# A change to a kernel

A Trainium2 kernel in raw Bass. Each change is traced through the code before it is run; then its result is given, and at the end why.

## The inputs

From the reference program:

~~~python
D_MODEL = 1024
BATCH = 1
SEQ = 256
DEPTH = 2
DEC_BATCH = 8
DEC_SEQ = 8
PAST_LEN = 256
PAGE_SIZE = 128
N_A_LAYERS = DEPTH // 2
N_B_LAYERS = DEPTH - N_A_LAYERS
A_HEADS = 8
A_DV = D_MODEL // A_HEADS
A_DK = A_DV // 2
A_HK = A_HEADS * A_DK
A_HV = A_HEADS * A_DV
A_PROJ = 2 * A_HK + 2 * A_HV + 2 * A_HEADS
MLSTM_CHUNK = 64
B_HEADS = 8
B_HD = D_MODEL // B_HEADS
B_HW = B_HEADS * B_HD
MOBA_BLOCK = 256
MOBA_TOPK = 3
PROMPT_Q_BLOCK = 16
D_FF = 2816
EPS = 1e-6
kernel_name = "yoco_mlstm_moba_macaron_step"
F32 = jnp.float32
_drawn_inputs = setup_inputs
def setup_inputs(seed: int = 0) -> dict:
    key = jax.random.key(seed)
    ks = jax.random.split(key, 24)
    n_pages = PAST_LEN // PAGE_SIZE
    n_pool = (DEC_BATCH * n_pages * 5) // 4
    nrm = jax.random.normal
    x_prompt = nrm(ks[0], (BATCH, SEQ, D_MODEL), F32)
    x_sample = nrm(ks[1], (DEC_BATCH, DEC_SEQ, D_MODEL), F32)
    state_c = 0.1 * nrm(ks[2], (N_A_LAYERS, DEC_BATCH, A_HEADS, A_DK, A_DV), F32)
    state_n = 0.1 * nrm(ks[3], (N_A_LAYERS, DEC_BATCH, A_HEADS, A_DK), F32)
    state_m = 0.5 * nrm(ks[4], (N_A_LAYERS, DEC_BATCH, A_HEADS), F32)
    cache_k = nrm(ks[5], (n_pool, PAGE_SIZE, B_HEADS, B_HD), F32)
    cache_v = nrm(ks[6], (n_pool, PAGE_SIZE, B_HEADS, B_HD), F32)
    page_table = jax.random.permutation(ks[7], n_pool)[:DEC_BATCH * n_pages].reshape(DEC_BATCH, n_pages).astype(jnp.int32)
    g_norm = 1.0 + 0.02 * nrm(ks[8], (DEPTH, 3, D_MODEL), F32)
    w_ffn_in = nrm(ks[9], (DEPTH, 2, D_MODEL, 2 * D_FF), F32) * D_MODEL ** -0.5
    w_ffn_out = nrm(ks[10], (DEPTH, 2, D_FF, D_MODEL), F32) * D_FF ** -0.5
    w_in_a = nrm(ks[11], (N_A_LAYERS, D_MODEL, A_PROJ), F32) * D_MODEL ** -0.5
    b_gate_a = jnp.concatenate([0.1 * nrm(ks[12], (N_A_LAYERS, A_HEADS), F32),
                                3.0 + 0.1 * nrm(ks[13], (N_A_LAYERS, A_HEADS), F32)], axis=-1)
    g_head_a = 1.0 + 0.02 * nrm(ks[14], (N_A_LAYERS, A_HV), F32)
    w_out_a = nrm(ks[15], (N_A_LAYERS, A_HV, D_MODEL), F32) * A_HV ** -0.5
    g_kv = 1.0 + 0.02 * nrm(ks[16], (D_MODEL,), F32)
    w_kv = nrm(ks[17], (D_MODEL, 2 * B_HW), F32) * D_MODEL ** -0.5
    w_q_b = nrm(ks[18], (N_B_LAYERS, D_MODEL, B_HW), F32) * D_MODEL ** -0.5
    w_out_b = nrm(ks[19], (N_B_LAYERS, B_HW, D_MODEL), F32) * B_HW ** -0.5
    g_final = 1.0 + 0.02 * nrm(ks[20], (D_MODEL,), F32)
    return {"x_prompt": x_prompt, "x_sample": x_sample, "state_c": state_c, "state_n": state_n,
            "state_m": state_m, "cache_k": cache_k, "cache_v": cache_v, "page_table": page_table,
            "g_norm": g_norm, "w_ffn_in": w_ffn_in, "w_ffn_out": w_ffn_out, "w_in_a": w_in_a,
            "b_gate_a": b_gate_a, "g_head_a": g_head_a, "w_out_a": w_out_a, "g_kv": g_kv,
            "w_kv": w_kv, "w_q_b": w_q_b, "w_out_b": w_out_b, "g_final": g_final}
def setup_inputs(seed=0):
    import zlib
    import numpy as np
    out = dict(_drawn_inputs(seed))
    spreads = {}
    factors = {'g_head_a': 5.491, 'g_kv': 8.074, 'g_final': 8.649}
    for name, (base, spread) in spreads.items():
        noise = np.random.default_rng([zlib.crc32(name.encode()), seed]).standard_normal(out[name].shape)
        drawn = base * np.exp(spread * noise) if base else spread * noise
        out[name] = __import__('jax').numpy.asarray(drawn.astype(out[name].dtype))
    for name, factor in factors.items():
        out[name] = (out[name] * factor).astype(out[name].dtype)
    return out
~~~

## The kernel

This version passes the check below. Parts that the changes do not touch are left out, as marked.

~~~python
from contextlib import ExitStack
import concourse.bass as bass
from concourse import mybir
D = 1024
KT = D // 128
TP, NB, TS = 256, 8, 8
NS = NB * TS
T = TP + NS
FF = 2816
FK = FF // 128
HALF = FK // 2
H = 8
DK, DV = 64, 128
HP = H // 2
PAST, PAGE = 256, 128
NPG = PAST // PAGE
EPS = 1e-6
BIG = 3e38
PAIR = 2 * KT * 128
OUTU = HALF * 128
RAW = 4
QKV_UNITS, O_UNITS = 8, 4
C_ID, C_ONE, C_CAP, C_ND, C_NDS, C_BM, C_LAST, C_SL = 0, 128, 256, 704, 1088, 1376, 1384, 1392
C_COLS = 1400
QB, SLOT, RB = 4, 32, 160
R_SEL, R_HALF, R_MUL, R_NEG, R_DEL, R_M0 = 0, 1024, 1280, 1600, 1920, 1928
R_COLS = 2248
P_G, P_HEAD, P_BI, P_BF = 0, 64, 72, 73
# ... lines 29 to 34 left out
        self.eng, self.sem, self.n = eng, sem, 0
# ... lines 36 to 39 left out
def trunk_program(nc, w_in, w_out, w_a, w_oa, w_kv, w_q, w_ob, w_gate, x_in, par_in, con_in, row_in,
# ... lines 41 to 46 left out
    with ctx:
        def sb(name, shape, dt=f32, where=ctx):
            return where.enter_context(nc.sbuf_tensor(name, shape, dt))
        def sem(name):
            return ctx.enter_context(nc.semaphore(name))
        raw = sb("raw", [128, RAW, PAIR])
# ... lines 53 to 55 left out
        h_hi = sb("h_hi", [128, KT, T], f32r)
        h_lo = sb("h_lo", [128, KT, T], f32r)
# ... lines 58 to 66 left out
        v_tok = sb("v_tok", [128, 3, H, DV + 1])
# ... lines 68 to 74 left out
        with ExitStack() as ov:
            with ExitStack() as own:
# ... lines 77 to 82 left out
                cols = sb("cols", [128, 3, 128], f32, own)
# ... lines 84 to 110 left out
            with ExitStack() as own:
                qa = sb("qa", [128, H, T], f32, own)
                q_spread = sb("q_spread", [128, H, 2, RB], f32, own)
                p_spread = sb("p_spread", [128, NPG, 4, 4, RB], f32, own)
                p_new = sb("p_new", [128, 4, 128], f32, own)
                ss = sb("ss", [128, 4, PAST + SLOT], f32, own)
                o_rows = sb("o_rows", [128, 4, DV], f32, own)
                st = sb("st", [128, 2, 6], f32, own)
                sst = sb("sst", [128, 3, 4], f32, own)
        npp = pmat[0:1, :]
        ident, ones = con[:, C_ID:C_ID + 128], con[:, C_ONE:C_ONE + 128]
        sel = row[:, R_SEL:R_SEL + 1024].rearrange("k (h p) -> k h p", h=H)
        bank = [ctx.enter_context(nc.psum_tensor(f"bank{i}", [128, 512], f32)) for i in range(8)]
# ... lines 124 to 129 left out
        loaded = [sem(f"raw_loaded{i}") for i in range(RAW)]
# ... lines 131 to 133 left out
        kv_used = sem("cache_unit_used")
# ... lines 135 to 200 left out
        pr_b = sem("prompt_scores_biased")
        pr_m = sem("prompt_max_done")
        pr_e = sem("prompt_exp_done")
        pr_p = sem("prompt_probs_done")
        pr_t = sem("prompt_probs_transposed")
        pr_tc = sem("prompt_probs_copied")
        pr_o = sem("prompt_outputs_done")
        pr_hi = sem("prompt_outputs_hi")
        pr_lo = sem("prompt_outputs_lo")
        sm_m = sem("sample_max_done")
        sm_e = sem("sample_exp_done")
# ... lines 212 to 218 stand in the diff
        FFN_UNITS = FK + 2 * KT
        U_FFN = [0, 0, 0, 0]
        at = 0
        U_FFN[0] = at; at += FFN_UNITS
        U_A = at; at += QKV_UNITS + O_UNITS
        U_OA = at; at += 4
        U_FFN[1] = at; at += FFN_UNITS
        U_KV = at; at += 8
        U_FFN[2] = at; at += FFN_UNITS
        U_Q = at; at += 4
        U_OB = at; at += 4
# ... lines 230 to 235 stand in the diff
        P_Q = P_KV + 8 + FK
        P_OB = P_Q + 4
        P_FFN = [0, P_OA, P_KV + 8, P_OB]
        HALVES = {1: ((10, 0),), 2: ((10, 1),), 3: ((11, 0),), 4: ((11, 1),), 5: ((12, 0),), 6: ((12, 1),),
                  7: ((13, 0), (13, 1))}
        XB = [0, 2 * KT, 3 * KT, 5 * KT]
        block = ctx.enter_context(nc.Block())
        def cached_at(r):
            c = r - U_OB if r < U_OB + 12 else r - U_OB - 2
            return c if 0 <= c < CACHE and r not in (U_OB + 12, U_OB + 13) else None
# ... lines 246 to 252 stand in the diff
            return U_OB + c if c < 12 else U_OB + c + 2
        def width(n):
            return OUTU if any(f + FK <= n < f + FFN_UNITS for f in U_FFN) else PAIR
        @block.sync
        def _(sp):
            def slot_free(r):
                before = r - RAW
                if before >= 0 and cached_at(before) is None:
                    sp.wait_ge(lo_done, unit_at(before) + 1)
                elif before >= 0:
                    sp.wait_ge(kv_used, cached_at(before) + 1)
            def load(r, src, w):
                slot_free(r)
                sp.dma_start(raw[:, r % RAW, 0:w], src).then_inc(loaded[r % RAW], 16)
            def ffn(f):
                base = raw_of(U_FFN[f])
                for k in range(RAW):
                    load(base + k, w_in[f, k], PAIR)
                    if f == 0 and k == 0:
                        for m in range(KT):
                            sp.dma_start(x[:, m, :], x_in[:, m, :]).then_inc(s_x[m], 16)
                    if f == 0 and k == 1:
                        sp.dma_start(con[:, :], con_in).then_inc(s_con, 16)
                        sp.dma_start(row[:, :], row_in).then_inc(s_con, 16)
                        sp.dma_start(wg[:, :, :], w_gate).then_inc(s_con, 16)
                        sp.dma_start(pages[:, :], pt_in).then_inc(s_pg, 16)
                with sp.Fori(0, (FK - RAW) // RAW) as i:
                    for j in range(RAW):
                        sp.wait_ge(lo_done, i * RAW + (U_FFN[f] + j + 1))
                        sp.dma_start(raw[:, (base + j) % RAW, 0:PAIR],
                                     w_in[f, bass.ds(i * RAW + (RAW + j), 1)].rearrange("a p c -> p (a c)")
                                     ).then_inc(loaded[(base + j) % RAW], 16)
                for k in range(FK - FK % RAW, FK):
# ... lines 286 to 288 left out
            sp.dma_start(par[:, :], par_in).then_inc(s_par, 16)
# ... lines 290 to 294 left out
            ffn(1)
            for k in range(8):
                load(U_KV + k, w_kv[k], PAIR)
            ffn(2)
            for k in range(4):
                load(U_Q + k, w_q[k], PAIR)
            sp.wait_ge(s_pg, 16)
# ... lines 302 to 314 stand in the diff
            for k in range(2):
                load(raw_of(U_OB + k), w_ob[k], PAIR)
            for c in range(12, CACHE):
                load_cache(c)
            for k in range(2, 4):
                load(raw_of(U_OB + k), w_ob[k], PAIR)
            ffn(3)
            for m in range(KT):
                sp.wait_ge(y_done, m + 1)
                sp.dma_start(y_out[:, m, :], x[:, m, :]).then_inc(s_y, 16)
            sp.wait_ge(s_y, 16 * KT)
            sp.wait_ge(cn_out, 16 * H)
            sp.wait_ge(cp_out_s, 16 * H)
            sp.wait_ge(s_out, 16 * 5)
        @block.tensor
        def _(pe):
# ... lines 331 to 334 left out
            def chunk(out, s, c):
                for kt in range(KT):
                    mm = chunk_part(out, s, c, kt)
                return mm
            def chunk_part(out, s, c, kt):
                w = (c * KT + kt) * 128
                return passes(out, w_hi[:, s, w:w + 128], w_lo[:, s, w:w + 128],
                              h_hi[:, kt, :], h_lo[:, kt, :], kt == 0, kt == KT - 1)
            def split_at_kt(count):
                return lambda kt: pe.wait_ge(hl_done, count + kt + 1)
            def pair_unit(n, p, n_at, p_at, h_wait=None, between=None, added=None):
# ... lines 346 to 351 left out
                if h_wait is None:
                    chunk(bank[b][:, 0:T], n_at % 2, 0)
                    chunk(bank[b + 1][:, 0:T], n_at % 2, 1).then_inc(unit_done, 1)
                else:
                    for kt in range(KT):
                        if kt == KT - 1 and between:
                            between()
                        h_wait(kt)
                        for c in range(2):
                            mm = chunk_part(bank[b + c][:, 0:T], n_at % 2, c, kt)
                    mm.then_inc(unit_done, 1)
# ... lines 363 to 376 left out
            def ffn(f, h_wait, between, behind=None):
# ... lines 378 to 386 left out
                def out_chunk(m, m_at, wait_hidden):
# ... lines 388 to 390 left out
                    for part in range(2):
                        pe.wait_ge(lo_done, m * 2 + (u + FK + part + 1))
                        s = (u + FK + part) % 2
                        for kt in range(HALF):
                            g = part * HALF + kt
                            if wait_hidden:
                                pe.wait_ge(hid_lo, FK * f + g + 1)
                            mm = passes(out, w_hi[:, s, kt * 128:kt * 128 + 128],
                                        w_lo[:, s, kt * 128:kt * 128 + 128],
                                        f_hi[:, g, :], f_lo[:, g, :], g == 0, g == FK - 1)
                        mm.then_inc(unit_done, 1)
# ... lines 402 to 407 left out
            def turn_values(p, v_unit):
                pe.wait_ge(pair_free, p + 1)
                for c in range(2):
# ... lines 411 to 414 left out
                    for t in range(3):
                        w = 128 if t < 2 else NS
                        mm = pe.transpose(bank[4 + g % 2][0:w, t * 128:t * 128 + 128],
                                          v_st[:, v_unit % 2, c, t * 128:t * 128 + w], ident)
                    mm.then_inc(tr_done, 1)
            ffn(0, split_at_kt(0), lambda: total(0))
            def gates():
                total(1)
                pe.wait_ge(wgg_done, KT)
                for kt in range(KT):
                    mm = pe.matmul(bank[7][0:40, 0:T], wg[:, kt, :], x[:, kt, :],
                                   start=(kt == 0), stop=(kt == KT - 1))
                mm.then_inc(gates_mm, 1)
            def turn_rows():
                pe.wait_ge(rows_a, 1)
                pe.wait_ge(rows_b, 4)
                for t in range(3):
                    w = 128 if t < 2 else NS
                    mm = pe.transpose(bank[6][0:w, t * 128:t * 128 + 128], rows[:, t * 128:t * 128 + w], ident)
                mm.then_inc(rows_t, 1)
                pe.wait_ge(ac_done, 2)
                for half in range(2):
                    mm = pe.matmul(bank[7][:, 0:32], row[:, R_HALF + 128 * half:R_HALF + 128 * half + 128],
                                   ac_rhs[:, half, :, :].rearrange("k a h -> k (a h)"),
                                   start=(half == 0), stop=(half == 1))
                mm.then_inc(acb_mm, 1)
            def turn_keys(t):
# ... lines 442 to 446 left out
                for hp in range(HP):
                    mm = pe.transpose(bank[6 + t % 2][0:w, hp * 128:hp * 128 + 128],
                                      kT[:, hp, t * 128:t * 128 + w], ident)
                mm.then_inc(kt_tr, 1)
# ... lines 451 to 472 left out
            def head_outputs(h):
# ... lines 474 to 496 left out
                for a in range(4):
                    mm = pe.matmul(bank[7][:, a * 128:a * 128 + 128],
                                   kwm[:, h % 2, 2 * a:2 * a + 2, :].rearrange("t b d -> t (b d)"),
                                   v_tok[0:64, 2, h, 0:DV], start=True, stop=True)
                mm.then_inc(head_o, 1)
            def head_turn(h):
# ... lines 503 to 505 left out
                for t in range(3):
                    w = 128 if t < 2 else NS
                    mm = pe.transpose(bank[3][:, t * 128:t * 128 + w], ot[0:w, t, :], ident[0:w, 0:w])
                mm.then_inc(ot_tr, 1)
# ... lines 510 to 525 left out
            units(U_A, P_A, 7, 8, h_wait=lambda kt: first_scores() if kt == KT // 2 else None)
            o_chunk(0)
            for h in range(H):
# ... lines 529 to 532 left out
                else:
# ... lines 534 to 536 left out
                    pe.matmul(bank[5][0:8, 0:8], con[0:64, C_LAST:C_LAST + 8], cols[0:64, 2, 64:72],
# ... lines 538 to 540 left out
            def gated_at_kt(kt):
                if kt == 2:
# ... lines 543 to 545 left out
                pe.wait_ge(hl_done, 2 * KT + kt + 1)
# ... lines 547 to 562 left out
            def prompt_scores(h):
                if h >= 1:
                    pe.wait_ge(pr_b, h)
# ... lines 566 to 568 left out
            def prompt_turn(h):
# ... lines 570 to 572 left out
                for i in range(3):
                    mm = pe.transpose(bank[6][:, i * 128:i * 128 + 128],
                                      pp[:, h % 2, i * 128:i * 128 + 128], ident)
                mm.then_inc(pr_t, 1)
            def prompt_outputs(h):
                pe.wait_ge(pr_tc, h + 1)
                if h >= 1:
                    pe.wait_ge(pr_lo, h)
                pe.matmul(bank[7][:, 0:256], v_tok[:, 0, h, 0:DV], pt[:, h % 2, 0:256], start=True, stop=False)
                pe.matmul(bank[7][:, 128:256], v_tok[:, 1, h, 0:DV], pt[:, h % 2, 256:384],
                          start=False, stop=True).then_inc(pr_o, 1)
            def new_scores(r):
                for k in range(QB):
# ... lines 586 to 635 stand in the diff
            pe.wait_ge(pair_free, P_Q + 4)
# ... lines 637 to 664 stand in the diff
        @block.scalar
        def _(sc):
            chain = Chain(sc, s_act)
            def split(n, n_at, r_val):
                for part in range(2):
                    split_half(n, n_at, r_val, part)
            def split_half(n, n_at, r_val, part):
                w = width(n_at) // 2
                if part == 0:
                    sc.wait_ge(loaded[raw_of(n_at) % RAW], r_val)
                    if n_at >= 2:
                        sc.wait_ge(unit_done, n - 1)
                sc.activation(w_hi[:, n_at % 2, part * w:part * w + w],
                              raw[:, raw_of(n_at) % RAW, part * w:part * w + w], ACT.Copy).then_inc(hi_done, 1)
            def split_at(n):
                if n < U_END:
                    split(n, n, loads_after(raw_of(n)))
            def update(j, m, norm, xr):
                sc.wait_ge(*xr)
                if norm is not None:
# ... lines 685 to 691 left out
            def h_split(m, norm):
                sc.activation(h_hi[:, m, :], x[:, m, :], ACT.Copy,
                              scale=par[:, P_G + KT * norm + m:P_G + KT * norm + m + 1]).then_inc(hh_done, 1)
            def root_of(j):
# ... lines 696 to 698 left out
                sc.activation(root[:, :], bank[6][:, 0:T], ACT.Sqrt, bias=epsc[:, 0:1], scale=1.0 / D
                              ).then_inc(root_done, 1)
            def hidden(f, k, k_at):
# ... lines 702 to 705 left out
                dst = f_hi[:, k, :] if isinstance(k, int) else \
                    f_hi[:, bass.ds(k, 1), :].rearrange("p a t -> p (a t)")
                sc.activation(dst, up[:, k_at % 2, :], ACT.Copy).then_inc(hid_hi, 1)
# ... lines 709 to 734 left out
            def copy_values(count):
                for c in range(2):
# ... lines 737 to 740 left out
                    sc.activation(v_tok[:, 0:2, h, 0:DV], b[:, 0:256].rearrange("p (t d) -> p t d", t=2), ACT.Copy)
                    sc.activation(v_tok[0:NS, 2, h, 0:DV], b[0:NS, 256:384], ACT.Copy).then_inc(tr_free, 1)
            def tanh(c):
                sc.wait_ge(o_kept, c + 1)
                sc.activation(og[:, c, :], og[:, c, :], ACT.Tanh, scale=0.5).then_inc(tanh_done, 1)
# ... lines 746 to 757 left out
            sc.activation(neg[:, T:384], fa[:, TP:T], ACT.Exp).then_inc(rows_b, 1)
            sc.wait_ge(mt_done, 1)
            sc.activation(rows[96:104, :], mt[:, :], ACT.Exp, scale=-1.0).then_inc(rows_b, 1)
# ... lines 761 to 771 left out
            sc.activation(cols[0:NS, 2, :], bank[6][0:NS, 256:384], ACT.Copy).then_inc(cols_done, 1)
# ... lines 773 to 780 left out
            def head_squares(h):
# ... lines 782 to 784 left out
                sc.activation(cpn[:, :], bank[2][0:DK, 0:DV], ACT.Copy).then_inc(cp_done, 1)
# ... lines 786 to 789 left out
            def head_scale(h):
# ... lines 791 to 793 left out
                for t in range(3):
                    sc.activation(ot[:, t, :], bank[6][:, t * (DV + 1):t * (DV + 1) + DV], ACT.Copy,
                                  scale=scl[:, t:t + 1]).then_inc(ot_done, 1)
            def z_split(h):
                sc.wait_ge(z_done, h + 1)
                sc.activation(h_hi[:, h, :], og[:, h, :], ACT.Copy).then_inc(hh_done, 1)
# ... lines 800 to 858 left out
            def prompt_exp(h):
# ... lines 860 to 862 left out
                for c, i in ((slice(0, 128), 0), (slice(128, 384), 1)):
                    sc.activation(pp[:, h % 2, c], pp[:, h % 2, c], ACT.Exp, bias=st[:, h % 2, i:i + 1],
                                  accum_out=st[:, h % 2, 2 + i:3 + i]).then_inc(pr_e, 1)
            def prompt_copy(h):
                sc.wait_ge(pr_t, h + 1)
                if h >= 2:
                    sc.wait_ge(pr_o, h - 1)
                sc.activation(pt[:, h % 2, :], bank[6][:, 0:384], ACT.Copy).then_inc(pr_tc, 1)
# ... lines 871 to 908 stand in the diff
                    update(5, 2 * k + c, None, (x_ready, 4 * KT + 2 * k + c + 1))
            def after_ob():
                resplit(N_B2, U_OB + 3, 5 * KT)
                square(5, 6)
                square(5, 7)
                split_at(U_FFN[3] + 1)
                root_of(5)
# ... lines 916 to 919 left out
        def _(ve):
# ... lines 921 to 924 left out
            def split_half(n, n_at, part):
                w = width(n_at) // 2
                c = slice(part * w, part * w + w)
                ve.wait_ge(hi_done, n * 2 + (part + 1))
                ins = ve.tensor_tensor(w_lo[:, n_at % 2, c], raw[:, raw_of(n_at) % RAW, c],
                                       w_hi[:, n_at % 2, c].bitcast(f32), ALU.subtract)
                if part:
                    ins.then_inc(lo_done, 1)
            def split_at(n):
                if n < U_END:
                    split(n, n)
            def h_lo_of(m, norm, count):
                ve.wait_ge(hh_done, count)
                ve.scalar_tensor_tensor(out=h_lo[:, m, :], in0=x[:, m, :],
                                        scalar=par[:, P_G + KT * norm + m:P_G + KT * norm + m + 1],
                                        in1=h_hi[:, m, :].bitcast(f32), op0=ALU.mult, op1=ALU.subtract
# ... lines 941 to 945 left out
            def scaled(f, k, k_at, p):
                b = 2 * ((P_FFN[f] + k_at) % 2)
                ve.wait_ge(unit_done, k + (U_FFN[f] + 1))
                ve.tensor_tensor(gate[:, k_at % 2, :], bank[b][:, 0:T], rms[:, :], ALU.mult).then_inc(gate_ready, 1)
                ve.tensor_tensor(up[:, k_at % 2, :], bank[b + 1][:, 0:T], rms[:, :], ALU.mult).then_inc(pair_free, 1)
            def hidden(f, k, k_at):
# ... lines 952 to 954 left out
                ve.tensor_tensor(up[:, k_at % 2, :], up[:, k_at % 2, :], act[:, k_at % 2, :], ALU.mult
# ... lines 956 to 959 left out
                else:
                    hi, lo = (t[:, bass.ds(k, 1), :].rearrange("p a t -> p (a t)") for t in (f_hi, f_lo))
                ve.tensor_tensor(lo, up[:, k_at % 2, :], hi.bitcast(f32), ALU.subtract).then_inc(hid_lo, 1)
            def add_out(f, m):
                ve.wait_ge(unit_done, U_FFN[f] + FK + 2 * m + 2)
                ve.scalar_tensor_tensor(out=x[:, m, :], in0=bank[4 + m % 2][:, 0:T], scalar=0.5,
                                        in1=x[:, m, :], op0=ALU.mult, op1=ALU.add).then_inc(x_ready, 1)
# ... lines 967 to 1006 left out
            def project(k):
                b = 2 * ((P_A + k) % 2)
                ve.wait_ge(unit_done, U_A + k + 1)
                for c in range(2):
                    src = bank[b + c][:, 0:T]
# ... lines 1012 to 1022 left out
            def keep_gate(c):
# ... lines 1024 to 1027 left out
                ve.tensor_tensor(og[:, c, :], bank[c % 2][:, 0:T], rms[:, :], ALU.mult).then_inc(o_kept, 1)
            def gate_half(c):
                ve.wait_ge(tanh_done, c + 1)
                ve.tensor_scalar(og[:, c, :], og[:, c, :], 0.5, 0.5, ALU.mult, ALU.add).then_inc(og_done, 1)
# ... lines 1032 to 1040 left out
            ve.scalar_tensor_tensor(out=fa[:, :], in0=fz[:, :], scalar=-1.0, in1=fz[:, :],
                                    op0=ALU.mult, op1=ALU.max).then_inc(abs_done, 1)
# ... lines 1043 to 1057 left out
            ve.tensor_tensor(fa[:, :], row[:, R_M0:R_M0 + T], cm[:, :], ALU.subtract).then_inc(dm_done, 1)
# ... lines 1059 to 1062 left out
            ve.tensor_tensor(g40[0:8, TP:T].rearrange(seqs, b=NB), tmp[:, TP:T].rearrange(seqs, b=NB),
                             cm[:, TP:T].rearrange(seqs, b=NB)[:, :, TS - 1:TS].to_broadcast([8, NB, TS]),
                             ALU.subtract).then_inc(aw_done, 1)
# ... lines 1066 to 1068 left out
            ve.tensor_copy(mo[:, 0:1], mt[:, TP - 1:TP]).then_inc(mo_done, 1)
# ... lines 1070 to 1096 left out
            def decay(h):
# ... lines 1098 to 1104 left out
                for half in range(2):
                    ve.tensor_tensor(
# ... lines 1107 to 1110 left out
                        ALU.mult).then_inc(qm_done, 1)
            def weights(h):
                ve.wait_ge(w_done, h + 1)
                ve.tensor_tensor(pmat[:, 0:448], bank[5][:, 0:448], dmat[:, :], ALU.mult).then_inc(p_done, 1)
            def outputs(h):
# ... lines 1116 to 1118 left out
                ve.tensor_tensor(den[:, :].unsqueeze(2), den[:, :].unsqueeze(2),
                                 o3[:, :, DV:DV + 1], ALU.max).then_inc(den_done, 1)
# ... lines 1121 to 1126 left out
                ve.scalar_tensor_tensor(out=var[:, :], in0=ssqh[:, :], scalar=1.0 / DV, in1=den[:, :],
                                        op0=ALU.mult, op1=ALU.add).then_inc(s_in, 1)
# ... lines 1129 to 1136 left out
            def gated(h):
                ve.wait_ge(ot_tr, h + 1)
                ve.wait_ge(og_done, h + 1)
                ve.scalar_tensor_tensor(out=og[:, h, :], in0=bank[3][:, 0:T],
                                        scalar=par[:, P_HEAD + h:P_HEAD + h + 1], in1=og[:, h, :],
                                        op0=ALU.mult, op1=ALU.mult).then_inc(z_done, 1)
# ... lines 1143 to 1198 left out
            def kv_post(k):
# ... lines 1200 to 1203 left out
                for c in range(2):
                    dst = k_all[:, 2 * k + c, :] if k < 4 else v_st[:, k % 2, c, :]
                    ins = ve.tensor_tensor(dst, bank[b + c][:, 0:T], rms[:, :], ALU.mult)
# ... lines 1207 to 1221 left out
            def q_post(k):
                b = 2 * ((P_Q + k) % 2)
                ve.wait_ge(unit_done, U_Q + k + 1)
                for c in range(2):
                    ins = ve.scalar_tensor_tensor(out=qa[:, 2 * k + c, :], in0=bank[b + c][:, 0:T],
                                                  scalar=128 ** -0.5, in1=rms[:, :],
                                                  op0=ALU.mult, op1=ALU.mult)
# ... lines 1229 to 1241 left out
            for q in range(2):
                ve.tensor_copy(q_spread[:, :, q, :].rearrange("p h (s x) -> p h s x", s=4)[:, :, :, 0:TS],
                               qa[:, :, TP + SLOT * q:TP + SLOT * q + SLOT].rearrange("p h (s t) -> p h s t", s=4)
                               ).then_inc(qa_sp, 1)
            def prompt_bias(h):
# ... lines 1247 to 1249 left out
                ve.scalar_tensor_tensor(out=pp[:, h % 2, :], in0=con[:, C_ND:C_ND + 384], scalar=SLOPE[h],
                                        in1=bank[5][:, 0:384], op0=ALU.mult, op1=ALU.add).then_inc(pr_b, 1)
                ve.wait_ge(pr_b, h + 1)
                for i, c in enumerate((slice(0, 128), slice(128, 384))):
                    ve.tensor_reduce(st[:, h % 2, i:i + 1], pp[:, h % 2, c], AX.X, ALU.max, negate=True
                                     ).then_inc(pr_m, 1)
            def prompt_probs(h):
                ve.wait_ge(pr_e, 2 * h + 2)
                chain.link(ve.reciprocal(st[:, h % 2, 4:6], st[:, h % 2, 2:4]))
                for i, c in enumerate((slice(0, 128), slice(128, 384))):
                    ins = ve.tensor_scalar(pp[:, h % 2, c], pp[:, h % 2, c], st[:, h % 2, 4 + i:5 + i], None,
                                           ALU.mult)
                ins.then_inc(pr_p, 1)
            def prompt_lo(h):
# ... lines 1264 to 1277 stand in the diff
                                   ).then_inc(sm_tc, 1)
# ... lines 1279 to 1305 stand in the diff
            def after_ob():
                for m in range(KT):
                    if m == 2:
                        add_pair(U_OB, P_OB, 3)
                    h_lo_of(m, N_B2, 7 * KT + m + 1)
                split_at(U_FFN[3] + 1)
                rms_of(5)
# ... lines 1313 to 1315 left out
            for m in range(KT):
                ve.scalar_tensor_tensor(out=x[:, m, :], in0=x[:, m, :],
                                        scalar=par[:, P_G + KT * N_FIN + m:P_G + KT * N_FIN + m + 1],
                                        in1=rms[:, :], op0=ALU.mult, op1=ALU.mult).then_inc(y_done, 1)
        @block.gpsimd
        def _(gp):
# ... lines 1322 to 1334 left out
            gp.memset(v_tok[:, :, :, DV:DV + 1], 1.0).then_inc(s_set, 1)
            gp.memset(v_tok[:, 2, :, 0:DV], 0.0).then_inc(s_set, 1)
# ... lines 1337 to 1342 left out
            gp.memset(cols[:, 2, :], 1.0).then_inc(zero_done, 1)
# ... lines 1344 to 1350 left out
            def keys_of(h):
                if h >= 2:
                    gp.wait_ge(head_o, h - 1)
                gp.tensor_tensor(kwm[:, h % 2, :, :],
                                 kw[0:NS, 2, h * DK:h * DK + DK].unsqueeze(1).to_broadcast([NS, NB, DK]),
                                 con[0:NS, C_BM:C_BM + NB].unsqueeze(2).to_broadcast([NS, NB, DK]), ALU.mult
# ... lines 1357 to 1377 left out
            gp.dma_start(v_out, v_tok[:, :, :, 0:DV]).then_inc(s_out, 16)
            add_squares(4)
            gp.wait_ge(unit_done, U_Q)
            gp.memset(q_spread[:, :, :, :], 0.0).then_inc(spread_set, 1)
            gp.memset(p_spread[:, :, :, :, :], 0.0).then_inc(spread_set, 1)
            gp.memset(p_new[:, :, :], 0.0).then_inc(spread_set, 1)
# ... lines 1384 to 1427 left out
def kernel(**inputs):
# ... lines 1429 to 1475 left out
    outs = {"y_out": (128, KT, T), "k_out": (128, H, T), "v_out": (128, 3, H, DV), "cp_out": (H, DK, DV),
# ... lines 1477 to 1493 left out
~~~

## The check

Each version is built for the chip and then run in the instruction-level simulator with its race detector on. The run must end, and the outputs must be finite and agree with the reference within bounds. A version can fail by a data race, a semaphore race, a deadlock, NaN or inf, wrong values, a read of memory that it has not written, or a refusal by the build. The simulator fills memory that was never written with NaN and refuses most reads of bytes that still belong to an earlier tile.

## Change 1, to the kernel above

~~~diff
--- before.py
+++ after.py
@@ -212,7 +212,9 @@
         sm_r = sem("sample_sums_inverted")
         sm_t = sem("sample_probs_transposed")
         sm_tc = sem("sample_probs_spread")
+        sm_og = sem("sample_first_heads_finished")
         sm_oc = sem("sample_outputs_copied")
+        sm_od = sem("sample_outputs_copied_by_vector")
         sm_ot = sem("sample_outputs_transposed")
         sm_hi = sem("sample_outputs_hi")
         sm_lo = sem("sample_outputs_lo")
@@ -230,6 +232,7 @@
         U_FFN[3] = at; at += FFN_UNITS
         U_END = at
         CACHE = 2 * NB
+        ORDER = (0, 2, 1, 3)
         P_A = FK
         P_OA = P_A + QKV_UNITS
         P_KV = P_OA + FK
@@ -246,7 +249,7 @@
         def unit_at(r):
             return r if r < U_OB else r - 12 if r < U_OB + 14 else r - CACHE
         def loads_after(r):
-            return sum(16 if cached_at(q) is None else 64 for q in range(r % RAW, r + 1, RAW))
+            return sum(16 if cached_at(q) is None else 16 * NPG for q in range(r % RAW, r + 1, RAW))
         def raw_of(n):
             return n if n < U_OB else n + 12 if n < U_OB + 2 else n + CACHE
         def raw_of_cache(c):
@@ -302,13 +305,12 @@
             def load_cache(c):
                 r = raw_of_cache(c)
                 src = kc_in if c < NB else vc_in
-                heads = slice(512 * (c // 4 % 2), 512 * (c // 4 % 2) + 512)
                 slot_free(r)
-                for j in range(2 * NPG):
-                    at = 2 * NPG * (c % 4) + j
+                for j in range(NPG):
+                    at = NPG * (c % NB) + j
                     page = sp.value_load(pages[0:1, at:at + 1], min_val=0, max_val=kc_in.shape[0] - 1)
-                    sp.dma_start(raw[:, r % RAW, j * 512:j * 512 + 512],
-                                 src[bass.ds(page, 1), :, heads].rearrange("a p c -> p (a c)")
+                    sp.dma_start(raw[:, r % RAW, j * 1024:j * 1024 + 1024],
+                                 src[bass.ds(page, 1), :, :].rearrange("a p c -> p (a c)")
                                  ).then_inc(loaded[r % RAW], 16)
             for c in range(12):
                 load_cache(c)
@@ -586,50 +588,57 @@
                     h, t = QB * (r // 2) + k, TP + SLOT * (r % 2)
                     pe.matmul(bank[r][SLOT * k:SLOT * k + SLOT, PAST:PAST + SLOT], qa[:, h, t:t + SLOT],
                               k_all[:, h, t:t + SLOT], start=True, stop=False, skip_group_check=True)
-            def cache_scores(c):
-                raw_at, g, j = raw_of_cache(c), c // 4, c % 4
-                r = 2 * g + j // 2
+            def cache_scores(b):
+                raw_at = raw_of_cache(b)
                 pe.wait_ge(loaded[raw_at % RAW], loads_after(raw_at))
-                keys = raw[:, raw_at % RAW, :].rearrange("p (s g h k) -> p s g h k", s=2, g=NPG, h=QB)
-                for s in range(2):
-                    b = 2 * j + s
-                    own = slice(SLOT * (b % 4), SLOT * (b % 4) + SLOT)
-                    for k in range(QB):
-                        mm = pe.matmul(bank[r][SLOT * k:SLOT * k + SLOT, 0:PAST], q_spread[:, QB * g + k, b // 4, own],
-                                       keys[:, s, :, k, :], start=False, stop=(b % 4 == 3), skip_group_check=True)
+                keys = raw[:, raw_at % RAW, :].rearrange("p (g h k) -> p g h k", g=NPG, h=H)
+                own = slice(SLOT * (b % 4), SLOT * (b % 4) + SLOT)
+                for h in range(H):
+                    k, out = h % QB, bank[2 * (h // QB) + b // 4]
+                    mm = pe.matmul(out[SLOT * k:SLOT * k + SLOT, 0:PAST], q_spread[:, h, b // 4, own],
+                                   keys[:, :, h, :], start=False, stop=(b % 4 == 3), skip_group_check=True)
                 mm.then_inc(kv_used, 1)
-            def turn_probs(r):
-                pe.wait_ge(sm_e, r + 1)
+            def turn_probs(i):
+                r = ORDER[i]
+                pe.wait_ge(sm_e, i + 1)
                 for pg in range(NPG):
                     pe.transpose(bank[r][:, pg * 128:pg * 128 + 128], ss[:, r, pg * PAGE:pg * PAGE + PAGE], ident)
                 w = SLOT * (r % 2) + SLOT
                 pe.transpose(bank[r][0:w, 256:384], ss[:, r, PAST + SLOT - w:PAST + SLOT], ident).then_inc(sm_t, 1)
-            def cache_outputs(c):
-                raw_at, g, j = raw_of_cache(NB + c), c // 4, c % 4
-                r = 2 * g + j // 2
-                out = bank[4 - g]
-                cols = slice(DV * (r % 2), DV * (r % 2) + DV)
-                if j % 2 == 0:
-                    pe.wait_ge(sm_tc, 3 * (3 if g else r) + 3)
-                    for k in range(QB):
-                        pe.matmul(out[SLOT * k:SLOT * k + SLOT, cols], p_new[:, r, SLOT * k:SLOT * k + SLOT],
-                                  v_tok[:, 2, QB * g + k, 0:DV], start=(j == 0), stop=False, skip_group_check=True)
+            def cache_outputs(b):
+                raw_at, q = raw_of_cache(NB + b), b // 4
+                own = slice(SLOT * (b % 4), SLOT * (b % 4) + SLOT)
+                if b % 4 == 0:
+                    pe.wait_ge(sm_tc, 6 * q + 6)
+                    for h in range(H):
+                        k, r = h % QB, 2 * (h // QB) + q
+                        pe.matmul(bank[4][SLOT * k:SLOT * k + SLOT, DV * r:DV * r + DV],
+                                  p_new[:, r, SLOT * k:SLOT * k + SLOT], v_tok[:, 2, h, 0:DV],
+                                  start=(b == 0 and h < QB), stop=False, skip_group_check=True)
                 pe.wait_ge(loaded[raw_at % RAW], loads_after(raw_at))
-                for s in range(2):
-                    b = 2 * j + s
-                    own = slice(SLOT * (b % 4), SLOT * (b % 4) + SLOT)
+                for g in range(2):
+                    r = 2 * g + q
                     for pg in range(NPG):
                         for k in range(QB):
-                            v = (s * NPG + pg) * 512 + k * 128
-                            mm = pe.matmul(out[SLOT * k:SLOT * k + SLOT, cols], p_spread[:, pg, r, k, own],
-                                           raw[:, raw_at % RAW, v:v + 128], start=False,
-                                           stop=(b % 4 == 3 and pg == 1), skip_group_check=True)
+                            v = pg * 1024 + (QB * g + k) * 128
+                            mm = pe.matmul(bank[4][SLOT * k:SLOT * k + SLOT, DV * r:DV * r + DV],
+                                           p_spread[:, pg, r, k, own], raw[:, raw_at % RAW, v:v + 128],
+                                           start=False, stop=(b % 4 == 3 and pg == 1), skip_group_check=True)
+                    if g == 0 and b == NB - 1:
+                        mm.then_inc(sm_og, 1)
                 mm.then_inc(kv_used, 1)
-            def turn_outputs(g):
-                pe.wait_ge(sm_oc, 2 * g + 2)
-                for q in range(2):
-                    mm = pe.transpose(bank[2 + 2 * g][:, q * 128:q * 128 + 128], o_rows[:, 2 * g + q, :], ident)
+            def turn_early_outputs():
+                pe.wait_ge(sm_oc, 2)
+                for g in range(2):
+                    mm = pe.transpose(bank[2][:, g * 128:g * 128 + 128], o_rows[:, 2 * g, :], ident)
                 mm.then_inc(sm_ot, 1)
+            def turn_late_outputs(g):
+                if g == 0:
+                    pe.wait_ge(pr_b, H)
+                    pe.wait_ge(sm_oc, 3)
+                else:
+                    pe.wait_ge(sm_od, 1)
+                pe.transpose(bank[5][:, g * 128:g * 128 + 128], o_rows[:, 2 * g + 1, :], ident).then_inc(sm_ot, 1)
             pe.wait_ge(pair_free, P_Q + 3)
             pe.wait_ge(x_ready, 4 * KT)
             prompt_scores(0)
@@ -637,28 +646,31 @@
             for r in range(4):
                 new_scores(r)
             pe.wait_ge(qa_sp, 2)
+            def cache_unit(c):
+                if c < NB:
+                    cache_scores(c)
+                else:
+                    cache_outputs(c - NB)
+            cache_unit(0)
             for h in range(H):
-                if h < H // 2:
-                    cache_scores(2 * h)
-                else:
-                    cache_outputs(2 * h - NB)
+                cache_unit(2 * h + 1)
                 prompt_turn(h)
                 if h + 1 < H:
                     prompt_scores(h + 1)
-                if h < H // 2:
-                    cache_scores(2 * h + 1)
-                else:
-                    cache_outputs(2 * h + 1 - NB)
-                if 1 <= h <= 4:
-                    turn_probs(h - 1)
-                prompt_outputs(h)
-                if h == 6:
-                    turn_outputs(0)
+                    if h in (2, 4):
+                        turn_probs(h - 2)
+                    cache_unit(2 * h + 2)
+                    prompt_outputs(h)
+                    if h in (2, 4):
+                        turn_probs(h - 1)
+                    if h == 6:
+                        turn_early_outputs()
+            turn_late_outputs(0)
+            turn_late_outputs(1)
+            prompt_outputs(H - 1)
             def attended_at_kt(kt):
-                if kt == 2:
-                    turn_outputs(1)
-                pe.wait_ge(sm_lo, kt // 4 + 1)
-            pe.wait_ge(pr_lo, H)
+                pe.wait_ge(pr_lo, kt + 1)
+                pe.wait_ge(sm_lo, kt // 4 + 2)
             units_to_x(U_OB, P_OB, 4 * KT, 0, 4, attended_at_kt)
             ffn(3, split_at_kt(7 * KT), None, lambda: total(5))
             total(6)
@@ -871,38 +883,48 @@
             def prompt_hi(h):
                 sc.wait_ge(pr_o, h + 1)
                 sc.activation(h_hi[:, h, 0:TP], bank[7][:, 0:TP], ACT.Copy).then_inc(pr_hi, 1)
-            def sample_exp(r):
-                sc.wait_ge(sm_m, r + 1)
+            def sample_exp(i):
+                r = ORDER[i]
+                sc.wait_ge(sm_m, i + 1)
                 sc.activation(ss[:, r, :], ss[:, r, :], ACT.Exp, bias=sst[:, 0, r:r + 1],
                               accum_out=sst[:, 1, r:r + 1]).then_inc(sm_e, 1)
-            def sample_rows(g):
-                sc.wait_ge(kv_used, NB + 4 * g + 4)
-                sc.wait_ge(sm_r, 2 * g + 2)
-                for q in range(2):
-                    sc.activation(o_rows[:, 2 * g + q, :], bank[4 - g][:, q * DV:q * DV + DV],
-                                  ACT.Copy, scale=sst[:, 2, 2 * g + q:2 * g + q + 1]).then_inc(sm_oc, 1)
-            def sample_hi(g):
-                sc.wait_ge(sm_ot, g + 1)
-                sc.activation(h_hi[:, 4 * g:4 * g + 4, TP:T].rearrange("p h (q x) -> p q h x", q=2),
-                              bank[2 + 2 * g][:, 0:256].rearrange("p (q h x) -> p q h x", q=2, h=QB), ACT.Copy
-                              ).then_inc(sm_hi, 1)
+            def sample_rows(r):
+                sc.activation(o_rows[:, r, :], bank[4][:, DV * r:DV * r + DV],
+                              ACT.Copy, scale=sst[:, 2, r:r + 1]).then_inc(sm_oc, 1)
+            def early_hi():
+                sc.wait_ge(sm_ot, 1)
+                sc.activation(h_hi[:, :, TP:TP + SLOT], bank[2][:, 0:256].rearrange("p (h x) -> p h x", h=H),
+                              ACT.Copy).then_inc(sm_hi, 1)
+            def late_hi(g):
+                sc.wait_ge(sm_ot, g + 2)
+                sc.activation(h_hi[:, 4 * g:4 * g + 4, TP + SLOT:T],
+                              bank[5][:, g * 128:g * 128 + 128].rearrange("p (h x) -> p h x", h=QB),
+                              ACT.Copy).then_inc(sm_hi, 1)
             for h in range(H):
                 if h >= 1:
                     prompt_copy(h - 1)
                 prompt_exp(h)
-                if 1 <= h <= 4:
+                if h in (2, 4):
+                    sample_exp(h - 2)
                     sample_exp(h - 1)
+                if h == 6:
+                    split_at(U_OB)
+                    sc.wait_ge(kv_used, NB + 4)
+                    sc.wait_ge(sm_r, 2)
+                    sample_rows(0)
+                    sample_rows(2)
                 if h >= 1:
                     prompt_hi(h - 1)
                 if h == 6:
-                    sample_rows(0)
-                    split_at(U_OB)
-            sample_hi(0)
-            split_at(U_OB + 1)
+                    split_at(U_OB + 1)
+            early_hi()
+            sc.wait_ge(sm_og, 1)
+            sc.wait_ge(sm_r, 3)
+            sample_rows(1)
             prompt_copy(H - 1)
+            late_hi(0)
+            late_hi(1)
             prompt_hi(H - 1)
-            sample_rows(1)
-            sample_hi(1)
             for k in range(3):
                 split_at(U_OB + 2 + k)
                 for c in range(2):
@@ -1264,14 +1286,16 @@
                 ve.wait_ge(pr_hi, h + 1)
                 ve.tensor_tensor(h_lo[:, h, 0:TP], bank[7][:, 0:TP], h_hi[:, h, 0:TP].bitcast(f32),
                                  ALU.subtract).then_inc(pr_lo, 1)
-            def sample_bias(r):
-                ve.wait_ge(kv_used, 2 * r + 2)
+            def sample_bias(i):
+                r = ORDER[i]
+                ve.wait_ge(kv_used, 4 * (i // 2) + 4)
                 chain.link(ve.scalar_tensor_tensor(
                     out=ss[:, r, :], in0=con[:, C_NDS:C_NDS + PAST + SLOT], scalar=con[:, C_SL + r // 2:C_SL + r // 2 + 1],
                     in1=bank[r][:, 0:PAST + SLOT], op0=ALU.mult, op1=ALU.add))
                 ve.tensor_reduce(sst[:, 0, r:r + 1], ss[:, r, :], AX.X, ALU.max, negate=True).then_inc(sm_m, 1)
-            def spread_probs(r):
-                ve.wait_ge(sm_t, r + 1)
+            def spread_probs(i):
+                r = ORDER[i]
+                ve.wait_ge(sm_t, i + 1)
                 for pg in range(NPG):
                     ve.tensor_copy(p_spread[:, pg, r, :, :].rearrange("p k (s x) -> p k s x", s=4)[:, :, :, 0:TS],
                                    bank[r][:, pg * 128:pg * 128 + 128].rearrange("p (k s t) -> p k s t", k=QB, s=4)
@@ -1279,27 +1303,41 @@
                 own = slice(SLOT * (r % 2), SLOT * (r % 2) + SLOT)
                 ve.tensor_copy(p_new[own, r, :], bank[r][own, 256:384]).then_inc(sm_tc, 1)
                 ve.reciprocal(sst[:, 2, r:r + 1], sst[:, 1, r:r + 1]).then_inc(sm_r, 1)
-            def sample_lo(g):
-                ve.wait_ge(sm_hi, g + 1)
-                ve.tensor_tensor(h_lo[:, 4 * g:4 * g + 4, TP:T].rearrange("p h (q x) -> p q h x", q=2),
-                                 bank[2 + 2 * g][:, 0:256].rearrange("p (q h x) -> p q h x", q=2, h=QB),
-                                 h_hi[:, 4 * g:4 * g + 4, TP:T].bitcast(f32).rearrange("p h (q x) -> p q h x", q=2),
-                                 ALU.subtract).then_inc(sm_lo, 1)
+            def last_rows():
+                ve.wait_ge(kv_used, 2 * NB)
+                ve.wait_ge(sm_r, 4)
+                ve.tensor_scalar(o_rows[:, 3, :], bank[4][:, 3 * DV:4 * DV], sst[:, 2, 3:4], None, ALU.mult
+                                 ).then_inc(sm_od, 1)
+            def early_lo():
+                ve.wait_ge(sm_hi, 1)
+                ve.tensor_tensor(h_lo[:, :, TP:TP + SLOT], bank[2][:, 0:256].rearrange("p (h x) -> p h x", h=H),
+                                 h_hi[:, :, TP:TP + SLOT].bitcast(f32), ALU.subtract).then_inc(sm_lo, 1)
+            def late_lo(g):
+                ve.wait_ge(sm_hi, g + 2)
+                ve.tensor_tensor(h_lo[:, 4 * g:4 * g + 4, TP + SLOT:T],
+                                 bank[5][:, g * 128:g * 128 + 128].rearrange("p (h x) -> p h x", h=QB),
+                                 h_hi[:, 4 * g:4 * g + 4, TP + SLOT:T].bitcast(f32), ALU.subtract).then_inc(sm_lo, 1)
             for h in range(H):
                 prompt_bias(h)
-                if 1 <= h <= 4:
+                if h in (2, 4):
+                    sample_bias(h - 2)
                     sample_bias(h - 1)
+                if h in (3, 5):
+                    spread_probs(h - 3)
+                if h == 6:
+                    split_at(U_OB)
                 prompt_probs(h)
                 if h >= 1:
                     prompt_lo(h - 1)
-                if 2 <= h <= 5:
+                if h in (3, 5):
                     spread_probs(h - 2)
                 if h == 6:
-                    split_at(U_OB)
-            sample_lo(0)
-            split_at(U_OB + 1)
+                    split_at(U_OB + 1)
+            early_lo()
+            last_rows()
+            late_lo(0)
+            late_lo(1)
             prompt_lo(H - 1)
-            sample_lo(1)
             for k in range(3):
                 add_pair(U_OB, P_OB, k)
                 split_at(U_OB + 2 + k)
~~~

### Trace

1. Hunks in order.
   - Semaphores `sm_og` and `sm_od` are added, and `ORDER = (0, 2, 1, 3)`.
   - `loads_after` counts `16 * NPG` = 32 per cache unit.
   - `load_cache` moves one sequence, all eight heads, as two DMAs of 1024 columns into `raw`.
   - `cache_scores(b)` writes banks 0 and 2 for b<4, then banks 1 and 3. `cache_outputs(b)` puts all four row groups into bank 4.
   - Output transposes go to bank 2 (early) and bank 5 (late).
   - The PE loop is reordered. ACT gets `sample_rows`, `early_hi`, `late_hi`. VectorE gets `last_rows`, `early_lo`, `late_lo`.

2. Do the loads fit and count correctly? `j * 1024:j * 1024 + 1024` for j=0,1 fills 0..2047, and PAIR is 2·8·128 = 2048. Two DMAs give 32, matching `16 * NPG`. The page index for c=7 is 14 and 15; for c=8 (values), `c % NB` = 0 restarts at 0. The last index is 15 of 16 pages.

3. Score layout. `"p (g h k)"` gives 2·8·128 columns, so `keys[:, :, h, :]` is 256 wide, as is the output 0:PAST. For b=5, h=6 the target is bank 3, k=2, rows 64..95, with `q_spread[:, 6, 1, 32:64]`. The spread puts sequence 1 at 40..47, hence rows 8..15 of the slot. `new_scores` issues `start=True` per quadrant first, so the first cache write finds clear bits and overwrites, and later ones add.

4. Does VectorE read finished scores? `sample_bias(0)` and `(1)` wait `kv_used` 4 and read banks 0 and 2, finished by b=0..3. Units 4..7 then write banks 1 and 3 only. `sample_bias(2)` and `(3)` wait 8. No bank is shared here.

5. Probability handoff. Each `spread_probs` adds 3 to `sm_tc`. i=0,1 are r=0,2, giving 6 for q=0; i=2,3 are r=1,3, giving 12. The wait `6 * q + 6` matches. `sm_r` 2 covers r=0,2, 3 covers r=1, and 4 covers r=3.

6. Accumulation flags in bank 4. At b=0, h=0..3 use `start=True` once in each of four quadrants, at columns 0..127. h=4..7 write columns 256..383 without start onto clear bits. b=4 writes 128..255 and 384..511, also clear. The Trainium skill's PSUM page says `first_mm` clears a bank × quadrant and that a write without it overwrites where the bit is clear, so the values are right.

7. Can the new PE order hang? PE h=2 does unit 5, turn 2, scores 3, `turn_probs(0)`, unit 6, outputs 2, `turn_probs(1)`. `turn_probs(0)` needs `sm_e` 1, which comes from ACT h=2 after `prompt_exp(2)` and from VectorE h=2 with `kv_used` 4, given by unit 3. Unit 8 (PE h=3) needs `sm_tc` 6. VectorE h=3 supplies it after `prompt_lo(2)`, which rests on outputs 2, already issued. Unit 12 (PE h=5) needs 12, from VectorE h=5 after `prompt_lo(4)`, resting on outputs 4. These chains end.

8. Slot chain. Cache 14 sits at `U_OB+16`, whose predecessor is weight unit `U_OB`; its load waits `lo_done` `U_OB+1`. ACT splits it at h=6 before waiting `kv_used` 12, which is unit 11 in PE h=5. VectorE splits it before `prompt_probs(6)`. Cache 15 needs the split of `U_OB+1`, at the end of h=6 on both engines. PE reaches unit 15 at h=7, and ACT's h=6 `prompt_hi(5)` needs outputs 5 only. No cycle.

9. Tail. Early transposes need `sm_oc` 2; ACT raises it at h=6. `early_hi`, then `sm_og` from unit 15, `sample_rows(1)` and `sm_oc` 3 feed `turn_late_outputs(0)`. `last_rows` needs `kv_used` 16 and raises `sm_od`, feeding late 1. Outputs 7 need `pr_tc` 8 and `pr_lo` 7, both available. `attended_at_kt` waits `sm_lo` 2 for kt 0..3 and 3 for kt 4..7, covering early plus the right late half. The removed wait `pr_lo, H` is replaced by `pr_lo, kt + 1`.

10. Late column placement: `h_hi[:, 4g:4g+4, 288:320]` takes 4·32 = 128 columns of bank 5, and early takes 8·32 = 256 of bank 2. Bank 2's old probabilities were read before `sm_tc` 12. Bank 5's last scores are closed by `pr_b, H`.

11. Does anyone read bank 4 while TensorE writes it? ACT h=6 does `sc.wait_ge(kv_used, NB + 4)` and then `sample_rows(0)`, reading `bank[4][:, 0:128]` on all 128 partitions. `kv_used` 12 is raised by unit 11 (b=3). PE's next bank 4 writes are unit 12 (h=5) and unit 13 (h=6), into columns 128.. and 384.. over all four quadrants. ACT's other predecessors are `prompt_copy(5)`, fed by turn 5 before unit 12, `prompt_exp(6)`, fed by scores 6 also before unit 12, the `U_OB` split and the wait for `sm_r` 2, which covers r=0,2. None holds it until unit 12 ends, and PE waits for no `sm_oc` until `turn_early_outputs`. The two are unordered, with disjoint bytes but the same bank and quadrants. The PSUM page says a TensorE write against a ScalarE read at disjoint columns still raises the collision, and asks for guarding by bank × quadrant. The old code used `bank[4 - g]`, so after `kv_used` 12 its writes went to bank 3.

12. The same pattern appears again. At b=7, `sm_og` fires after g=0, while g=1's eight matmuls still write bank 4 columns 384.. and ACT may read columns 128..255. `early_hi` usually delays ACT, but no semaphore does. In bank 5, `turn_late_outputs(1)` waits only `sm_od` and writes columns 128..255 while `late_hi(0)` or `late_lo(0)` may read 0..127.

13. Weighing. Layout, counts, flags and wait chains all close. The open fault is bank 4, met first at `sample_rows(0)` and `sample_rows(2)` against units 12 and 13, then at `sm_og`, then in bank 5. Byte ranges never overlap, so a detector looking only at bytes would let it through; that is the main doubt. Since a bank conflict counts as a race, the forecast is a data race on bank 4.

Verdict before the run: it fails with a data race (chance of passing: 45 in 100).

### Result

The version failed with a data race.

~~~text
PsumBankConflict: PSUM bank conflict (core 0): Activation READ(bank4) and the earlier PE WRITE(bank4) both use PSUM bank 4, partitions 0-31, and nothing orders them: the earlier instruction is PE instruction #6557 and engine Activation is only synchronized with PE instructions through #6552.
Prior Instruction I-5038 :  PE Matmult out=[dt.float32@bank4_set+384:[[512, 32], [1, 128]]] in=[dt.float32@v_tok_set+2580:[[3096, 128], [1, 128]], dt.float32@p_new_set+384:[[512, 128], [1, 32]]] start_tensor_calc=False stop_tensor_calc=False tile_size=(128, 32) tile_position=(0, 0) 
Current Instruction I-7091 : ACT Activation wait:S[sample_sums_inverted]>=2 out=[dt.float32@o_rows_set:[[512, 128], [1, 128]]] in=[dt.float32@bank4_set:[[512, 128], [1, 128]], 0, dt.float32@sst_set+8:[[12, 128], [1, 1]], 0] func=ActivationFunctionType.Copy  update:S[sample_outputs_copied]++1
~~~

## Trying a fix

Step 11 found it. PE #6557 is `cache_outputs(4)` opening h=4, r=3 at `bank4_set+384`; `sample_rows(0)` reads bank 4, ordered only through #6552. The late groups need other banks; step 12's `sm_og` and bank 5 overlaps need the same separation.

~~~diff
--- before.py
+++ after.py
@@ -613,7 +613,7 @@
                     for h in range(H):
                         k, r = h % QB, 2 * (h // QB) + q
-                        pe.matmul(bank[4][SLOT * k:SLOT * k + SLOT, DV * r:DV * r + DV],
+                        pe.matmul(bank[r if q else 4][SLOT * k:SLOT * k + SLOT, DV * r:DV * r + DV],
                                   p_new[:, r, SLOT * k:SLOT * k + SLOT], v_tok[:, 2, h, 0:DV],
-                                  start=(b == 0 and h < QB), stop=False, skip_group_check=True)
+                                  start=(q == 1 or h < QB), stop=False, skip_group_check=True)
                 pe.wait_ge(loaded[raw_at % RAW], loads_after(raw_at))
                 for g in range(2):
@@ -622,5 +622,5 @@
                         for k in range(QB):
                             v = pg * 1024 + (QB * g + k) * 128
-                            mm = pe.matmul(bank[4][SLOT * k:SLOT * k + SLOT, DV * r:DV * r + DV],
+                            mm = pe.matmul(bank[r if q else 4][SLOT * k:SLOT * k + SLOT, DV * r:DV * r + DV],
                                            p_spread[:, pg, r, k, own], raw[:, raw_at % RAW, v:v + 128],
                                            start=False, stop=(b % 4 == 3 and pg == 1), skip_group_check=True)
@@ -639,5 +639,5 @@
                 else:
                     pe.wait_ge(sm_od, 1)
-                pe.transpose(bank[5][:, g * 128:g * 128 + 128], o_rows[:, 2 * g + 1, :], ident).then_inc(sm_ot, 1)
+                pe.transpose(bank[5 - g][:, g * 128:g * 128 + 128], o_rows[:, 2 * g + 1, :], ident).then_inc(sm_ot, 1)
             pe.wait_ge(pair_free, P_Q + 3)
             pe.wait_ge(x_ready, 4 * KT)
@@ -890,5 +890,5 @@
                               accum_out=sst[:, 1, r:r + 1]).then_inc(sm_e, 1)
             def sample_rows(r):
-                sc.activation(o_rows[:, r, :], bank[4][:, DV * r:DV * r + DV],
+                sc.activation(o_rows[:, r, :], bank[r if r % 2 else 4][:, DV * r:DV * r + DV],
                               ACT.Copy, scale=sst[:, 2, r:r + 1]).then_inc(sm_oc, 1)
             def early_hi():
@@ -899,5 +899,5 @@
                 sc.wait_ge(sm_ot, g + 2)
                 sc.activation(h_hi[:, 4 * g:4 * g + 4, TP + SLOT:T],
-                              bank[5][:, g * 128:g * 128 + 128].rearrange("p (h x) -> p h x", h=QB),
+                              bank[5 - g][:, g * 128:g * 128 + 128].rearrange("p (h x) -> p h x", h=QB),
                               ACT.Copy).then_inc(sm_hi, 1)
             for h in range(H):
@@ -1307,5 +1307,5 @@
                 ve.wait_ge(kv_used, 2 * NB)
                 ve.wait_ge(sm_r, 4)
-                ve.tensor_scalar(o_rows[:, 3, :], bank[4][:, 3 * DV:4 * DV], sst[:, 2, 3:4], None, ALU.mult
+                ve.tensor_scalar(o_rows[:, 3, :], bank[3][:, 3 * DV:4 * DV], sst[:, 2, 3:4], None, ALU.mult
                                  ).then_inc(sm_od, 1)
             def early_lo():
@@ -1316,5 +1316,5 @@
                 ve.wait_ge(sm_hi, g + 2)
                 ve.tensor_tensor(h_lo[:, 4 * g:4 * g + 4, TP + SLOT:T],
-                                 bank[5][:, g * 128:g * 128 + 128].rearrange("p (h x) -> p h x", h=QB),
+                                 bank[5 - g][:, g * 128:g * 128 + 128].rearrange("p (h x) -> p h x", h=QB),
                                  h_hi[:, 4 * g:4 * g + 4, TP + SLOT:T].bitcast(f32), ALU.subtract).then_inc(sm_lo, 1)
             for h in range(H):
~~~

Rows r=1 and r=3 go to banks 1 and 3, free once `sm_tc` reaches 12; each quadrant opens with `start=True` there. Bank 4 keeps the early rows and takes the second late transpose after `sm_oc` 3. `sm_oc` 3 and `sm_od` 1 also close the reads before the output projection reuses banks 1 and 3. No count or space changes. The remaining risk is a second fault in left-out lines or in the reordered tail; it looks small. Chance of passing: 86 in 100.

The patched version passed the check.

The run confirms that with the late groups in `bank[r if q else 4]` and the late transposes in `bank[5 - g]` the check passes; the patched version was not run on a chip. No run tested the `bank[5 - g]` hunks alone, so the need for them rests on step 12's reading of the code. The patch cures the fault and adds no wait. It gives up the packing of all four groups into bank 4 and of both late transposes into bank 5. Bank 0, read out by `sm_tc` 6, could have taken r=1.

## Why change 1 failed

The deciding rule is in the message and the Trainium skill's PSUM page: guard by bank × quadrant, not by bytes. The old kernel gave these lines no extra wait; `bank[4 - g]` protected them by sending group 1 to bank 3. The page reports error 1004 and mostly wrong reader data for overlapping TensorE writes and ScalarE reads, so a run on a chip can end with that error and wrong values.

The trace in hindsight. Step 11 decided it.

The doubt in step 13, whether the detector looks only at bytes, is settled: it reports a bank conflict for disjoint columns.

Step 12's further faults were not reported. The patched version has neither, through banks 1 and 3 and `bank[5 - g]`.

Step 12's remark that `early_hi` usually delays ACT has no support in the printed code: `early_hi` waits only for `sm_ot` 1, which TensorE raises before unit 15, so it need not hold ACT past `sm_og`.

Two read pairs were missed, both unordered and both split by bank in the patched version: `sample_rows(1)` with `last_rows` on bank 4, and `late_hi(1)` with `late_lo(0)` on bank 5. The PSUM page counts ScalarE and VectorE reads as colliding.

To carry over. When accumulators that lived in separate PSUM banks are packed into one, check each access against every access by another engine to that bank and quadrant, later TensorE writes and ScalarE or VectorE reads included. A wait that covers only the reader's own columns does not order them.
